# Attention loads moved to the GpSimd DMA queue, with a separate output staging tile for the gated latent attention result

A Trainium2 kernel in Tile, reviewed for correctness before it was run.

## The reference

~~~python
import jax, jax.numpy as jnp
from jax import lax
import numpy as np
D_MODEL = 1024
BATCH = 1
SEQ = 256
DEPTH = 1
DEC_BATCH = 1
DEC_SEQ = 2048
PAST_LEN = 256
GRID_W = 64
EPS = 1e-6
NEG_INF = -1e30
NA_HEADS = 8
NA_HEAD_DIM = 64
NA_WIDTH = NA_HEADS * NA_HEAD_DIM
NA_WIN_H = 8
NA_WIN_W = 16
NA_BAND_W = 2 * NA_WIN_W
LRU_WIDTH = 512
LRU_BLOCKS = 8
LRU_BLOCK = LRU_WIDTH // LRU_BLOCKS
LRU_CONV = 4
LRU_C = 8.0
CONV_WIDTH = 512
CONV_K = 3
SPLIT_SIZES = (NA_WIDTH,) * 4 + (LRU_WIDTH,) * 2 + (CONV_WIDTH,) * 4 + (D_MODEL,) * 3
IN_COLS = sum(SPLIT_SIZES)
SPLIT_IDX = tuple(np.cumsum(SPLIT_SIZES)[:-1].tolist())
kernel_name = 'hybrid_dit_natten_rglru_shortconv_step'
def _rmsnorm(x, g):
    x32 = x.astype(jnp.float32)
    y = x32 * lax.rsqrt(jnp.mean(x32 * x32, axis=-1, keepdims=True) + EPS)
    return y.astype(x.dtype) * g
def _dwconv(x, w, left, right):
    K = w.shape[0]
    L = x.shape[1]
    xp = jnp.pad(x, ((0, 0), (left, right), (0, 0)))
    y = w[0] * xp[:, 0:L]
    for j in range(1, K):
        y = y + w[j] * xp[:, j:j + L]
    return y
def _lin_combine(e1, e2):
    a1, b1 = e1
    a2, b2 = e2
    return a1 * a2, a2 * b1 + b2
def _rglru(u, wa, ba, wx, bx, lam, h0, reverse):
    bsz, L, W = u.shape
    ub = u.reshape(bsz, L, LRU_BLOCKS, LRU_BLOCK)
    r = jax.nn.sigmoid(jnp.einsum('blnj,njk->blnk', ub, wa).reshape(bsz, L, W) + ba)
    i = jax.nn.sigmoid(jnp.einsum('blnj,njk->blnk', ub, wx).reshape(bsz, L, W) + bx)
    log_a = (-LRU_C * r.astype(jnp.float32)) * jax.nn.softplus(-lam.astype(jnp.float32))
    a = jnp.exp(log_a)
    b = jnp.sqrt(-jnp.expm1(2.0 * log_a)) * (i * u).astype(jnp.float32)
    a_cum, h = lax.associative_scan(_lin_combine, (a, b), axis=1, reverse=reverse)
    if h0 is not None:
        h = h + a_cum * h0.astype(jnp.float32)[:, None, :]
    h_last = h[:, 0] if reverse else h[:, -1]
    return h.astype(u.dtype), h_last.astype(u.dtype)
def _context_attention(q, k, v):
    s = jnp.einsum('bqhd,bkhd->bhqk', q, k).astype(jnp.float32) * (NA_HEAD_DIM ** -0.5)
    p = jax.nn.softmax(s, axis=-1).astype(v.dtype)
    o = jnp.einsum('bhqk,bkhd->bqhd', p, v)
    return o.reshape(q.shape[0], q.shape[1], NA_WIDTH)
def _neighbourhood_attention(q, k, v, ctx_k, ctx_v, rpb):
    bsz, L, H, Dh = q.shape
    rows = L // GRID_W
    kh = min(NA_WIN_H, rows)
    kw, kb = NA_WIN_W, NA_BAND_W
    ncb = GRID_W // kw
    r = np.arange(rows)
    row_idx = np.clip(r - kh // 2, 0, rows - kh)[:, None] + np.arange(kh)[None, :]
    win_start = np.clip(np.arange(GRID_W) - kw // 2, 0, GRID_W - kw)
    q_col = (np.arange(ncb) * kw)[:, None] + np.arange(kw)[None, :]
    band_idx = np.clip(np.arange(ncb) * kw - kw // 2, 0, GRID_W - kb)[:, None] + np.arange(kb)[None, :]
    qs = win_start[q_col][:, :, None]
    col_valid = (band_idx[:, None, :] >= qs) & (band_idx[:, None, :] < qs + kw)
    row_off = row_idx - r[:, None] + NA_WIN_H - 1
    col_off = np.clip(band_idx[:, None, :] - q_col[:, :, None], 1 - kw, kw - 1) + kw - 1
    bias = rpb[:, row_off[:, None, None, :, None], col_off[None, :, :, None, :]].astype(jnp.float32)
    bias = jnp.where(col_valid[None, None, :, :, None, :], bias, NEG_INF)
    bias = jnp.transpose(bias, (1, 2, 0, 3, 4, 5)).reshape(rows, ncb, H, kw, kh * kb)
    ri = row_idx[:, None, :, None]
    ci = band_idx[None, :, None, :]
    k_band = k.reshape(bsz, rows, GRID_W, H, Dh)[:, ri, ci]
    v_band = v.reshape(bsz, rows, GRID_W, H, Dh)[:, ri, ci]
    q_blk = q.reshape(bsz, rows, ncb, kw, H, Dh)
    scale = Dh ** -0.5
    s_loc = jnp.einsum('brnqhd,brnikhd->brnhqik', q_blk, k_band).reshape(bsz, rows, ncb, H, kw, kh * kb)
    s_ctx = jnp.einsum('brnqhd,bchd->brnhqc', q_blk, ctx_k)
    s = jnp.concatenate([s_loc.astype(jnp.float32) * scale + bias,
                         s_ctx.astype(jnp.float32) * scale], axis=-1)
    p = jax.nn.softmax(s, axis=-1).astype(v.dtype)
    p_loc = p[..., :kh * kb].reshape(bsz, rows, ncb, H, kw, kh, kb)
    p_ctx = p[..., kh * kb:]
    o = (jnp.einsum('brnhqik,brnikhd->brnqhd', p_loc, v_band)
         + jnp.einsum('brnhqc,bchd->brnqhd', p_ctx, ctx_v))
    return o.reshape(bsz, L, H * Dh)
def _layer(x, cond, norm_g, w_mod, b_mod, w_in, na_rpb, lru_conv_w, lru_conv_b,
           lru_wa, lru_ba, lru_wx, lru_bx, lru_lam, conv_w, w_br_na, w_br_lru,
           w_br_conv, w_out, ctx_k=None, ctx_v=None, ctx_h=None):
    bsz, L, _ = x.shape
    shift, scale, gate = jnp.split(jax.nn.silu(cond) @ w_mod + b_mod, 3, axis=-1)
    xm = _rmsnorm(x, norm_g) * (1.0 + scale[:, None]) + shift[:, None]
    (q, k, v, g_na, u, g_lru, c_b, c_c, c_h, g_conv,
     m_na, m_lru, m_conv) = jnp.split(xm @ w_in, SPLIT_IDX, axis=-1)
    heads = (bsz, L, NA_HEADS, NA_HEAD_DIM)
    q, k, v = q.reshape(heads), k.reshape(heads), v.reshape(heads)
    is_ctx = ctx_k is None
    if is_ctx:
        o_na = _context_attention(q, k, v)
        h0_f, h0_b = None, None
    else:
        o_na = _neighbourhood_attention(q, k, v, ctx_k, ctx_v, na_rpb)
        h0_f, h0_b = ctx_h[:, 0], ctx_h[:, 1]
    u_f = _dwconv(u, lru_conv_w[0], LRU_CONV - 1, 0) + lru_conv_b[0]
    u_b = _dwconv(u, lru_conv_w[1], 0, LRU_CONV - 1) + lru_conv_b[1]
    h_f, hT_f = _rglru(u_f, lru_wa[0], lru_ba[0], lru_wx[0], lru_bx[0], lru_lam[0], h0_f, False)
    h_b, hT_b = _rglru(u_b, lru_wa[1], lru_ba[1], lru_wx[1], lru_bx[1], lru_lam[1], h0_b, True)
    o_conv = c_b * _dwconv(c_c * c_h, conv_w, CONV_K // 2, CONV_K - 1 - CONV_K // 2)
    merged = (jax.nn.sigmoid(m_na) * ((o_na * jax.nn.silu(g_na)) @ w_br_na)
              + jax.nn.sigmoid(m_lru) * (((h_f + h_b) * jax.nn.silu(g_lru)) @ w_br_lru)
              + jax.nn.sigmoid(m_conv) * ((o_conv * jax.nn.silu(g_conv)) @ w_br_conv))
    x = x + gate[:, None] * (merged @ w_out)
    if is_ctx:
        return x, k, v, jnp.stack([hT_f, hT_b], axis=1)
    return x
def setup_inputs(seed: int = 0) -> dict:
    key = jax.random.key(seed)
    ks = jax.random.split(key, 26)
    def nrm(i, shape, s):
        return jax.random.normal(ks[i], shape, jnp.float32) * s
    d = D_MODEL
    u = jax.random.uniform(ks[25], (DEPTH, 2, LRU_WIDTH), jnp.float32, 0.9, 0.999)
    a0 = u ** (1.0 / LRU_C)
    return {
        'x_prompt': nrm(0, (BATCH, SEQ, d), 1.0),
        'x_sample': nrm(1, (DEC_BATCH, DEC_SEQ, d), 1.0),
        'cache_k': nrm(2, (DEC_BATCH, DEPTH, PAST_LEN, NA_HEADS, NA_HEAD_DIM), 1.0),
        'cache_v': nrm(3, (DEC_BATCH, DEPTH, PAST_LEN, NA_HEADS, NA_HEAD_DIM), 1.0),
        'state_lru': nrm(4, (DEC_BATCH, DEPTH, 2, LRU_WIDTH), 0.5),
        'c': nrm(5, (DEC_BATCH, d), 1.0),
        'c_ctx': nrm(6, (d,), 1.0),
        'norm_g': 1.0 + nrm(7, (DEPTH, d), 0.02),
        'w_mod': nrm(8, (DEPTH, d, 3 * d), 0.5 * d ** -0.5),
        'b_mod': nrm(9, (DEPTH, 3 * d), 0.01),
        'w_in': nrm(10, (DEPTH, d, IN_COLS), d ** -0.5),
        'na_rpb': nrm(11, (DEPTH, NA_HEADS, 2 * NA_WIN_H - 1, 2 * NA_WIN_W - 1), 0.1),
        'lru_conv_w': nrm(12, (DEPTH, 2, LRU_CONV, LRU_WIDTH), LRU_CONV ** -0.5),
        'lru_conv_b': nrm(13, (DEPTH, 2, LRU_WIDTH), 0.01),
        'lru_wa': nrm(14, (DEPTH, 2, LRU_BLOCKS, LRU_BLOCK, LRU_BLOCK), LRU_BLOCK ** -0.5),
        'lru_ba': nrm(15, (DEPTH, 2, LRU_WIDTH), 0.01),
        'lru_wx': nrm(16, (DEPTH, 2, LRU_BLOCKS, LRU_BLOCK, LRU_BLOCK), LRU_BLOCK ** -0.5),
        'lru_bx': nrm(17, (DEPTH, 2, LRU_WIDTH), 0.01),
        'lru_lam': jnp.log(a0) - jnp.log1p(-a0),
        'conv_w': nrm(18, (DEPTH, CONV_K, CONV_WIDTH), CONV_K ** -0.5),
        'w_br_na': nrm(19, (DEPTH, NA_WIDTH, d), NA_WIDTH ** -0.5),
        'w_br_lru': nrm(20, (DEPTH, LRU_WIDTH, d), LRU_WIDTH ** -0.5),
        'w_br_conv': nrm(21, (DEPTH, CONV_WIDTH, d), CONV_WIDTH ** -0.5),
        'w_out': nrm(22, (DEPTH, d, d), d ** -0.5),
        'final_g': 1.0 + nrm(23, (d,), 0.02),
    }
def reference(x_prompt, x_sample, cache_k, cache_v, state_lru, c, c_ctx, norm_g, w_mod, b_mod,
              w_in, na_rpb, lru_conv_w, lru_conv_b, lru_wa, lru_ba, lru_wx, lru_bx, lru_lam,
              conv_w, w_br_na, w_br_lru, w_br_conv, w_out, final_g):
    xp, xs = x_prompt, x_sample
    cond_ctx = c_ctx[None, :]
    new_k, new_v, new_h = [], [], []
    for l in range(DEPTH):
        lw = (norm_g[l], w_mod[l], b_mod[l], w_in[l], na_rpb[l], lru_conv_w[l], lru_conv_b[l],
              lru_wa[l], lru_ba[l], lru_wx[l], lru_bx[l], lru_lam[l], conv_w[l],
              w_br_na[l], w_br_lru[l], w_br_conv[l], w_out[l])
        xp, k_l, v_l, h_l = _layer(xp, cond_ctx, *lw)
        new_k.append(k_l)
        new_v.append(v_l)
        new_h.append(h_l)
        xs = _layer(xs, c, *lw, cache_k[:, l], cache_v[:, l], state_lru[:, l])
    y_prompt = _rmsnorm(xp, final_g)
    y_sample = _rmsnorm(xs, final_g)
    new_cache_k = jnp.stack(new_k, axis=1)
    new_cache_v = jnp.stack(new_v, axis=1)
    new_state_lru = jnp.stack(new_h, axis=1)
    return (y_prompt, y_sample, new_cache_k, new_cache_v, new_state_lru)
_drawn_inputs = setup_inputs
def setup_inputs(seed=0):
    import zlib
    import numpy as np
    out = dict(_drawn_inputs(seed))
    spreads = {}
    factors = {'cache_k': 8.0,
     'cache_v': 6.846,
     'state_lru': 15.886,
     'norm_g': 3.039,
     'na_rpb': 200.0,
     'lru_ba': 38.034,
     'lru_bx': 29.165,
     'final_g': 25.234,
     'lru_conv_b': 3.539}
    for name, (base, spread) in spreads.items():
        noise = np.random.default_rng([zlib.crc32(name.encode()), seed]).standard_normal(out[name].shape)
        drawn = base * np.exp(spread * noise) if base else spread * noise
        out[name] = __import__('jax').numpy.asarray(drawn.astype(out[name].dtype))
    for name, factor in factors.items():
        out[name] = (out[name] * factor).astype(out[name].dtype)
    return out
~~~

## The kernel before

This version passed the check below.

Parts that the change does not touch are left out, as marked.

~~~python
from contextlib import ExitStack
import concourse.bass as bass
import concourse.tile as tile
from concourse import mybir
from concourse.masks import make_identity
F32 = mybir.dt.float32
BF16 = mybir.dt.bfloat16
F32R = mybir.dt.float32r
AF = mybir.ActivationFunctionType
ALU = mybir.AluOpType
AX = mybir.AxisListType
PSUM = bass.MemoryType.PSUM
P = 128
D = 1024
KD = 8
NCTX = 256
NLAT = 2048
T = NCTX + NLAT
ORDA, ORDB = (1, 2, 0), (3, 4)
CH = [(0, 256)] + [(256 + 512 * i, 512) for i in range(4)]
EPS = 1e-6
DEPTH, PB = 2, 5
NEG = -1e30
HEADS = 8
HD = 64
BS = (0, 8, 24, 32)
C_NG = 0
C_BM = 8
C_CW = 32
C_CB = 64
C_BA = 72
C_BX = 80
C_LAM = 88
C_ST = 96
C_KW = 104
C_C = 116
NPK = 132
def build(nc, tc, H):
    es = ExitStack()
    V, S, G, TE, SY = nc.vector, nc.scalar, nc.gpsimd, nc.tensor, nc.sync
    LD = [SY]
    def r2f(ap):
        return ap.bitcast(F32)
    def split(src, hi, lo, lo_eng=V):
        S.copy(hi, src)
        lo_eng.tensor_tensor(lo, src, r2f(hi), ALU.subtract)
    def rstd(st):
        V.tensor_scalar(st[:, 0], st[:, 0], 1.0 / D, EPS, ALU.mult, ALU.add)
# ... lines 49 to 56 left out
    def scratch(name, shape):
        return tc.dram_tile(shape, F32, name=name)
    d_q, d_k = scratch("d_q", [512, 2, T]), scratch("d_k", [HEADS, 2, HD, T])
    d_ck = scratch("d_ck", [HEADS, 2, HD, 256])
    d_v = scratch("d_v", [NCTX, 512])
    d_vb = scratch("d_vb", [HEADS, P, 8, 4, HD])
    d_gna = scratch("d_gna", [512, T])
    d_u = scratch("d_u", [512, T])
    d_glru = scratch("d_glru", [512, T])
    d_hf = scratch("d_hf", [512, T])
    d_z = scratch("d_z", [1536, T])
    d_sig = scratch("d_sig", [3072, T])
    d_mrg = scratch("d_mrg", [1024, T])
    d_gate = scratch("d_gate", [2, D])
    cp = es.enter_context(tc.tile_pool(name="cp", bufs=1))
    ident = cp.tile([P, P], F32, tag="ident", name="ident")
    make_identity(nc, ident)
    pk = cp.tile([P, NPK], F32, tag="pk", name="pk")
    SY.dma_start(pk, H["pk"])
    tiny = cp.tile([P, 1], F32, tag="tiny", name="tiny")
    G.memset(tiny, 1e-30)
    one = cp.tile([P, 1], F32, tag="one", name="one")
    G.memset(one, 1.0)
    sp2 = cp.tile([P, 8], F32, tag="sp2", name="sp2")
    nsp = cp.tile([P, 8], F32, tag="nsp", name="nsp")
    hba = cp.tile([P, 8], F32, tag="hba", name="hba")
    hbx = cp.tile([P, 8], F32, tag="hbx", name="hbx")
    shft = cp.tile([P, 8, 2], F32, tag="shft", name="shft")
    amod = cp.tile([P, 8, 2], F32, tag="amod", name="amod")
    sc = cp.tile([P, 8, 2], F32, tag="sc", name="sc")
    hst = cp.tile([P, 4], F32, tag="hst", name="hst")
    chl = cp.tile([P, 4], F32, tag="chl", name="chl")
    cbg = cp.tile([P, 4], F32, tag="cbg", name="cbg")
    zcl = cp.tile([P, 4], F32, tag="zcl", name="zcl")
    psA = es.enter_context(tc.tile_pool(name="psA", bufs=1, space=PSUM))
    def bank(name):
        return psA.tile([P, 512], F32, tag="bank", name=name, bufs=8)
    p1 = ExitStack()
    ep = p1.enter_context(tc.tile_pool(name="ep", bufs=2))
    wp = p1.enter_context(tc.tile_pool(name="wp", bufs=2))
    xp = p1.enter_context(tc.tile_pool(name="xp", bufs=1))
    x0s = ExitStack()
    x0p = x0s.enter_context(tc.tile_pool(name="x0p", bufs=1))
    XS = {1: "A", 2: "B", 3: "A", 4: "B", 0: "0"}
    xh, xl = {}, {}
    def new_x(ci):
        n = CH[ci][1]
        pool = x0p if ci == 0 else xp
        xh[ci] = pool.tile([P, KD, n], F32R, tag=f"xh{XS[ci]}", name=f"xh{ci}")
        xl[ci] = pool.tile([P, KD, n], F32R, tag=f"xl{XS[ci]}", name=f"xl{ci}")
    def load_w(m):
        hi = wp.tile([P, KD, P], F32R, tag="whi", name=f"whi{m}", bufs=3)
        lo = wp.tile([P, KD, P], F32R, tag="wlo", name=f"wlo{m}", bufs=3)
        for q in (0, 1):
            raw = wp.tile([P, 4, P], F32, tag="wraw", name=f"wraw{m}_{q}", bufs=4)
# ... lines 112 to 123 left out
    def ev_copy(dst, j):
        def f(ci, t0, n, ps):
            o = ep.tile([P, 512], F32, tag="ev", name="evc", bufs=3)
# ... lines 127 to 129 left out
    def ev_tanh(dst, j):
        def f(ci, t0, n, ps):
            o = ep.tile([P, 512], F32, tag="ev", bufs=3, name="evm")
# ... lines 133 to 135 left out
    def ev_silu(dst, j):
        def f(ci, t0, n, ps):
            t = ep.tile([P, 512], F32, tag="evt", name="evt")
            o = ep.tile([P, 512], F32, tag="ev", bufs=3, name="evs")
# ... lines 140 to 161 left out
    def load_x(pool, ci, bufs):
        t0, n = CH[ci]
        out = []
        for j in range(n // P):
            xt = pool.tile([P, D], F32, tag="xt", name=f"xt{ci}_{j}", bufs=bufs)
# ... lines 167 to 169 left out
    def prep(pool, ci, xts):
# ... lines 171 to 173 left out
        st = pool.tile([P, 4, 4], F32, tag="st", name=f"st{ci}", bufs=2)
        for j in range(nt):
            sq = pool.tile([P, D], BF16, tag="sqj", name=f"sqj{ci}_{j}", bufs=1)
# ... lines 177 to 181 left out
        for kk in range(KD):
# ... lines 183 to 185 left out
            tm = pool.tile([P, 512], F32, tag="tm", name=f"tm{ci}_{kk}", bufs=3)
# ... lines 187 to 189 left out
    with tc.tile_pool(name="p0", bufs=2) as p0:
        cc = pk[:, C_C : C_C + 16]
        scv = sc.rearrange("p k c -> p (k c)")
        th = p0.tile([P, 16], F32, tag="th", name="th")
# ... lines 194 to 196 left out
        wms = [xp.tile([P, 2, 2 * D], F32, tag=t, name=f"wm{t}") for t in ("xhB", "xlB")]
        wms += [p0.tile([P, 2, 2 * D], F32, tag="wm", name=f"wm{i}", bufs=2) for i in range(2)]
# ... lines 199 to 210 left out
        for i in range(4):
            mr_ = p0.tile([P, 512], F32, tag="tm", name=f"mrow{i}", bufs=3)
# ... lines 213 to 232 left out
        z = p0.tile([P, 8], F32, tag="z", name="z", bufs=1)
        w = p0.tile([P, 8], F32, tag="w", name="w", bufs=1)
        w2 = p0.tile([P, 8], F32, tag="w2", name="w2", bufs=1)
# ... lines 236 to 251 left out
    def values(order, side=None):
        with tc.tile_pool(name="vp", bufs=1, reuse_waits="tile") as vp:
            hi = vp.tile([P, KD, 512], F32R, tag="vhi", name="vhi")
            lo = vp.tile([P, KD, 512], F32R, tag="vlo", name="vlo")
            for k in range(KD):
                raw = vp.tile([P, 2, 256], F32, tag="vraw", name=f"vraw{k}", bufs=2)
                SY.dma_start(raw, H["w_v"][:, :, k, :].rearrange("h p c -> p h c"))
                split(raw.rearrange("p h c -> p (h c)"), hi[:, k, :], lo[:, k, :], G)
            for ci in order:
                t0, n = CH[ci]
                for j in range(n // P):
# ... lines 263 to 267 left out
                    o = ep.tile([P, 512], F32, tag="ev", bufs=3, name=f"vo{ci}_{j}")
                    S.copy(o, ps)
                    r0 = t0 + j * P
                    if ci == 0:
                        S.dma_start(d_v[r0 : r0 + P, :], o)
                        S.dma_start(H["o_v"][r0 : r0 + P, :], o)
                    else:
                        row = (r0 - NCTX) // 64
                        for r in (0, 1):
                            for b in range(4):
                                p0 = (row + r) % 4 * 32
                                (S if r else SY).dma_start(
                                    d_vb[:, p0 : p0 + 32, row // 4, b, :].rearrange("h c f -> c h f"),
                                    o[64 * r + BS[b] : 64 * r + BS[b] + 32, :].rearrange("c (h f) -> c h f", f=HD))
                    if side:
                        side.tick()
    deferred = []
    def key_out(eq, kc, j):
# ... lines 286 to 288 left out
        ko = eq.tile([P, 256], F32, tag="ko", name="ko", bufs=1)
# ... lines 290 to 292 left out
    def store_hilo(d, j, t0, n, hi, lo):
        for a, p, Q in ((0, hi, S), (1, lo, SY)):
            if d is d_q:
                Q.dma_start(d[j * P : (j + 1) * P, a, t0 : t0 + n], r2f(p[:, :n]))
                continue
            for b in (0, 1):
                Q.dma_start(d[2 * j + b, a, :, t0 : t0 + n], r2f(p[b * HD : (b + 1) * HD, :n]))
    def ev_hilo(eq, d, j, scale, keep):
        def f(ci, t0, n, ps):
            hi = eq.tile([P, 512], F32R, tag="evh", name="evh")
            lo = eq.tile([P, 512], F32R, tag="evl", name="evl")
            if scale != 1.0 and ci > 0:
                qo = ep.tile([P, 512], F32, tag="ev", bufs=3, name="qo")
# ... lines 306 to 308 left out
            else:
                S.activation(hi[:, :n], ps, AF.Copy, scale=scale)
                V.scalar_tensor_tensor(lo[:, :n], ps, scale, r2f(hi[:, :n]), ALU.mult, ALU.subtract)
            store_hilo(d, j, t0, n, hi, lo)
            if keep and ci == 0:
                kc = eq.tile([P, 256], F32, tag="kc", bufs=2, name="kc")
# ... lines 315 to 319 left out
    def gate_rows(eq):
        for hf in (0, 1):
            hs = slice(512 * hf, 512 * hf + 512)
            bg = ep.tile([P, 512], F32, tag="evt", name=f"bg{hf}")
# ... lines 324 to 326 left out
            for kk in range(KD + 1):
                if kk < KD:
                    wg = eq.tile([P, 512], F32, tag="wg", name=f"wg{hf}_{kk}", bufs=2)
# ... lines 330 to 336 left out
    def cached_keys(eq):
        for j in range(4):
            cr = ep.tile([P, 512], F32, tag="ev", bufs=3, name=f"cr{j}")
            SY.dma_start(cr[:, :256], H["ck"][j * P : (j + 1) * P, :])
            hi = eq.tile([P, 512], F32R, tag="evh", name="ckh")
            lo = eq.tile([P, 512], F32R, tag="evl", name="ckl")
            split(cr[:, :256], hi[:, :256], lo[:, :256], G)
            store_hilo(d_ck, j, 0, 256, hi, lo)
    def lru_steps(lp, second):
        for j in range(4):
            for dr in (0, 1):
                raw = lp.tile([P, 2, P], F32, tag="graw", name="graw")
                gh = lp.tile([P, 2, P], F32R, tag="gh", name="gh")
                gl = lp.tile([P, 2, P], F32R, tag="gl", name="gl")
# ... lines 351 to 355 left out
                for ci in order:
                    t0, n = CH[ci]
                    rows = slice(j * P, (j + 1) * P)
                    lo_lim, hi_lim = (0, 256) if ci == 0 else (256, T)
                    ut = lp.tile([P, 515], F32, tag="ut", name="ut", bufs=2)
# ... lines 361 to 364 left out
                    if b1 < a0 + n + 3:
                        G.memset(ut[:, b1 - a0 : n + 3], 0.0)
                    SY.dma_start(ut[:, b0 - a0 : b1 - a0], d_u[rows, b0:b1])
                    uf = lp.tile([P, 512], F32, tag="uf", name="uf", bufs=2)
                    def cw(tap):
                        c = C_CW + (dr * 4 + tap) * 4 + j
                        return pk[:, c : c + 1]
                    S.activation(uf[:, :n], ut[:, 0:n], AF.Identity, bias=pk[:, C_CB + pc : C_CB + pc + 1],
                                 scale=cw(0))
                    for tap in (1, 2, 3):
                        V.scalar_tensor_tensor(uf[:, :n], ut[:, tap : tap + n], cw(tap), uf[:, :n],
                                               ALU.mult, ALU.add)
                    uh = lp.tile([P, 512], F32R, tag="uh", name="uh")
                    ul = lp.tile([P, 512], F32R, tag="ul", name="ul")
# ... lines 379 to 381 left out
                    for gi in (0, 1):
# ... lines 383 to 386 left out
                        t = lp.tile([P, 512], F32, tag=f"tg{gi}", name="tg", bufs=2)
                        S.activation(t[:, :n], pg[:, :n], AF.Tanh,
                                     bias=(hba if gi == 0 else hbx)[:, pc : pc + 1], scale=0.5)
                        tg.append(t)
                    tr, ti = tg
                    ea = lp.tile([P, 512], F32, tag="ea", name="ea")
                    S.activation(ea[:, :n], tr[:, :n], AF.Exp, bias=nsp[:, pc : pc + 1],
                                 scale=nsp[:, pc : pc + 1])
                    S.activation(tr[:, :n], tr[:, :n], AF.Tanh, bias=sp2[:, pc : pc + 1],
                                 scale=sp2[:, pc : pc + 1])
                    sq = lp.tile([P, 512], F32, tag="sq", name="sq", bufs=2)
                    S.activation(sq[:, :n], tr[:, :n], AF.Sqrt, bias=tiny)
                    h = lp.tile([P, 512], F32, tag="h", name="h", bufs=2)
                    S.activation(ea[:, :n], ea[:, :n], AF.Identity, bias=one)
                    V.scalar_tensor_tensor(h[:, :n], tr[:, :n], 1.0, ea[:, :n], ALU.add, ALU.mult)
                    V.scalar_tensor_tensor(ea[:, :n], h[:, :n], 4.0, ea[:, :n], ALU.subtract, ALU.mult)
# ... lines 403 to 413 left out
                    if dr == 0:
                        V.tensor_tensor_scan(h[:, :n], tr[:, :n], sq[:, :n], init, ALU.mult, ALU.add)
                        last = h[:, n - 1 : n]
                        SY.dma_start(d_hf[rows, t0 : t0 + n], h[:, :n])
                        if ci == 2:
                            V.tensor_copy(hst[:, j : j + 1], last)
# ... lines 420 to 423 left out
                    if ci == 0:
                        SY.dma_start(H["o_st"][dr, rows].unsqueeze(1), last)
                    else:
                        prev = last
                    if dr == 1:
                        hf = lp.tile([P, 512], F32, tag="hf", name="hf")
                        sg = lp.tile([P, 512], F32, tag="sg", name="sg")
                        SY.dma_start(hf[:, :n], d_hf[rows, t0 : t0 + n])
                        SY.dma_start(sg[:, :n], d_glru[rows, t0 : t0 + n])
                        V.tensor_tensor(hf[:, :n], hf[:, :n], h[:, :n], ALU.add)
                        V.scalar_tensor_tensor(hf[:, :n], hf[:, :n], 0.5, sg[:, :n], ALU.mult, ALU.mult)
                        SY.dma_start(d_z[512 + j * P : 512 + (j + 1) * P, t0 : t0 + n], hf[:, :n])
    def conv_tiles(vc, j, order):
        tb = CH[order[0]][0] if 0 not in order else 0
        nb = sum(CH[ci][1] for ci in order)
        row = vc.tile([P, nb], F32, tag="row", name=f"row{j}_{order[0]}", bufs=1)
        edge = vc.tile([P, 2, 5], F32, tag="edge", name=f"edge{j}_{order[0]}", bufs=2)
# ... lines 441 to 447 left out
        def ev_h(ci, t0, n, ps):
# ... lines 449 to 454 left out
            if ci == 3:
                f = vc.tile([P, 1], F32, tag="fix", name=f"fix{j}", bufs=2)
                V.tensor_tensor(f, x[:, 0:1], kw(2), ALU.mult)
                V.scalar_tensor_tensor(f, f, cbg[:, j : j + 1], zcl[:, j : j + 1], ALU.mult, ALU.add)
                SY.dma_start(d_z[1024 + j * P : 1024 + (j + 1) * P, t0 - 1 : t0], f)
        def ev_b(ci, t0, n, ps):
            y = vc.tile([P, 512], F32, tag="y", name="y", bufs=2)
# ... lines 462 to 466 left out
                left = chl[:, j : j + 1] if ci == 3 else edge[:, 1, ci - 1 : ci]
                V.scalar_tensor_tensor(y[:, 0:1], left, kw(0), y[:, 0:1], ALU.mult, ALU.add)
            if ci in (1, 3):
                V.scalar_tensor_tensor(y[:, n - 1 : n], edge[:, 0, ci + 1 : ci + 2], kw(2),
                                       y[:, n - 1 : n], ALU.mult, ALU.add)
            if ci == 2:
                V.tensor_copy(cbg[:, j : j + 1], ps[:, n - 1 : n])
            V.tensor_tensor(x, y[:, :n], ps, ALU.mult)
        def ev_g(ci, t0, n, ps):
            t = ep.tile([P, 512], F32, tag="evt", name="evt")
            o = ep.tile([P, 512], F32, tag="ev", bufs=3, name="evz")
            S.activation(t[:, :n], ps, AF.Tanh, scale=0.5)
            V.scalar_tensor_tensor(o[:, :n], t[:, :n], 1.0, ps, ALU.add, ALU.mult)
            ne = n
            if ci == 2:
                V.scalar_tensor_tensor(cbg[:, j : j + 1], cbg[:, j : j + 1], 0.5, o[:, n - 1 : n],
                                       ALU.mult, ALU.mult)
                ne = n - 1
            V.scalar_tensor_tensor(o[:, :n], o[:, :n], 0.5, part(t0, n), ALU.mult, ALU.mult)
            if ci == 2:
                V.tensor_copy(zcl[:, j : j + 1], o[:, n - 1 : n])
            SY.dma_start(d_z[1024 + j * P : 1024 + (j + 1) * P, t0 : t0 + ne], o[:, :ne])
        return [(28 + j, ev_c), (32 + j, ev_h), (24 + j, ev_b), (36 + j, ev_g)]
    AT, PRE = [None], []
    def attend1(nm, qs, keys, bias, nloc):
        nk = nloc + 256
        p = PRE.pop() if PRE else AT[0].tile([P, 736], F32, tag="p", name=f"p{nm}", bufs=4)
        st = AT[0].tile([P, 4], F32, tag="ast", name=f"ast{nm}", bufs=8)
        sc_ = bank(f"sc{nm}")
        for i in (0, 1):
            TE.matmul(sc_[:, :256], qs[i], keys[-1], start=(i == 0), stop=(i == 1))
        if nloc:
            sl = bank(f"sl{nm}")
            for i in (0, 1):
                TE.matmul(sl[:, :nloc], qs[i], keys[0], start=(i == 0), stop=(i == 1))
        V.tensor_scalar(p[:, nloc:nk], sc_[:, :256], 1.0, None, ALU.mult, ALU.max, accum_out=st[:, 0:1])
        if nloc:
            V.tensor_tensor_reduce(p[:, :nloc], sl[:, :nloc], bias, 1.0, st[:, 0:1], ALU.add, ALU.max,
                                   st[:, 1:2])
            mx = st[:, 1:2]
        else:
            mx = st[:, 0:1]
        V.tensor_scalar(st[:, 2:3], mx, -1.0, None, ALU.mult)
        S.activation(p[:, :nk], p[:, :nk], AF.Exp, bias=st[:, 2:3], accum_out=st[:, 3:4])
        V.reciprocal(st[:, 3:4], st[:, 3:4])
        V.tensor_scalar(p[:, :nk], p[:, :nk], st[:, 3:4], None, ALU.mult)
        return p
    def attend2(nm, p, pv, oap):
        pT = AT[0].tile([P, 640], F32, tag="pT", name=f"pT{nm}", bufs=4)
        base, todo = 0, []
        for bi, part in enumerate(pv):
            tb = bank(f"t{bi}{nm}")
            off = 0
            for c0, v, keys, q0, q1 in part:
                w = q1 - q0
                TE.transpose(tb[:, off : off + w], p[q0:q1, c0 : c0 + P], ident[q0:q1, q0:q1])
                todo.append((oap(q0, q1), v[:keys], pT[:keys, base + off : base + off + w]))
                off += w
            S.copy(pT[:, base : base + off], tb[:, :off])
            base += off
        return todo
    def attend3(todos):
        for i in range(max(len(x) for x in todos)):
            for todo in todos:
                if i < len(todo):
                    o, lhsT, rhs = todo[i]
                    TE.matmul(o, lhsT, rhs, start=(i == 0), stop=(i == len(todo) - 1))
    pend, tpd = [], []
    def unit(nm, qs, keys, bias, pv, oap, nloc, fin=None):
        p = attend1(nm, qs, keys, bias, nloc)
        pend.append((nm, p, pv, oap, fin))
        if len(pend) > DEPTH:
            advance()
    def advance():
        if pend:
            old = pend.pop(0)
            tpd.append((attend2(*old[:4]), old[4]))
        if len(tpd) > 2 or (tpd and not pend):
            two = [tpd.pop(0) for _ in range(min(2, len(tpd)))]
            attend3([todo for todo, _ in two])
            for _, fin in two:
                if fin:
                    fin()
    def flush():
        while pend or tpd:
            advance()
            yield
    def rows(h):
        return slice(h * HD, h * HD + HD)
    def twice(h, t0, n):
        return d_q[rows(h), :, t0 : t0 + n].unsqueeze(0).broadcast_to([2, HD, 2, n])
    def prompt_steps(pp, first_loads):
        ts = {}
        def load(h):
            qp = pp.tile([P, 2, 256], F32R, tag="qp", name=f"qp{h}")
            kp = pp.tile([P, 256], F32R, tag="ck", name=f"kp{h}")
            sp = pp.tile([HD, 256], F32, tag="sp", name=f"sp{h}", bufs=3)
            SY.dma_start(r2f(qp), twice(h, 0, 256))
            SY.dma_start(r2f(kp), d_k[h, :, :, 0:256].rearrange("a p n -> (a p) n"))
            SY.dma_start(sp, d_gna[rows(h), 0:256])
            ts[h] = qp, kp, sp
        load(0)
        vpr = pp.tile([P, 2, 512], F32, tag="vpr", name="vpr", bufs=1)
        SY.dma_start(vpr, d_v[0:256, :].rearrange("(a p) c -> p a c", p=P))
        for _ in range(8):
            yield
        for h in range(HEADS):
            if h == 1:
                first_loads()
            if h + 1 < HEADS:
                load(h + 1)
            qp, kp, sp = ts.pop(h)
            o = bank(f"op{h}")
            def fin(sp=sp, o=o, h=h):
                for a in range(2):
                    V.scalar_tensor_tensor(sp[:, a * P : (a + 1) * P], o[a * HD : a * HD + HD, a * P : (a + 1) * P],
                                           0.5, sp[:, a * P : (a + 1) * P], ALU.mult, ALU.mult)
                SY.dma_start(d_z[rows(h), 0:256], sp)
            for a in range(2):
                def oap(q0, q1, a=a, o=o):
                    return o[a * HD : a * HD + HD, a * P + q0 : a * P + q1]
                unit(f"p{h}_{a}", [qp[:, i, a * P : (a + 1) * P] for i in (0, 1)], [kp], None,
                     [[(c * P, vpr[:, c, rows(h)], P, 0, P) for c in range(2)]], oap, 0,
                     fin if a == 1 else None)
                yield
    GR = [(0, 0, 11, 0), (1, 4, 15, 1), (2, 12, 15, 1), (3, 20, 12, 2)]
    FULL = {0: [(0, 0, P), (1, 0, P), (2, 64, P)], 3: [(1, 0, P), (2, 0, P), (0, 0, 64)]}
    MID = [(1, 0, P), (2, 0, P), (0, 0, 64), (3, 64, P)]
    def latent_steps(at, gs):
        cv = at.tile([P, 2, 512], F32, tag="cv", name=f"cv{gs[0]}", bufs=1)
        row0 = GR[gs[0]][1]
        nrows = GR[gs[-1]][1] + GR[gs[-1]][2] - row0
        nrow_max = max(GR[g][2] for g in gs)
        nq = (nrows + 3) // 4
        heads, groups, bias = {}, {}, {}
        def load_head(h):
            kd = at.tile([P, nrows * 64], F32R, tag="kd", name=f"kd{row0}_{h}")
            t0 = 256 + row0 * 64
            SY.dma_start(r2f(kd), d_k[h, :, :, t0 : t0 + nrows * 64].rearrange("a p n -> (a p) n"))
            ck = at.tile([P, 256], F32R, tag="ck", name=f"ck{row0}_{h}")
            SY.dma_start(r2f(ck), d_ck[h].rearrange("a p n -> (a p) n"))
            heads[h] = [kd, ck, None]
        def load_values(h):
            vb = at.tile([P, nq, 4, HD], F32, tag="vb", name=f"vb{row0}_{h}")
            SY.dma_start(vb, d_vb[h][:, row0 // 4 : row0 // 4 + nq])
            heads[h][2] = vb
        def load_group(g, h):
            _, _, nrow, bi = GR[g]
            qs = at.tile([P, 2, 512], F32R, tag="qs", name=f"qs{g}_{h}")
            SY.dma_start(r2f(qs), twice(h, 256 + 512 * g, 512))
            if (bi, h) not in bias:
                bt = at.tile([P, 3, nrow_max * 32], F32, tag="bt", name=f"bt{bi}_{h}")
                SY.dma_start(bt[:, :, : nrow * 32], H[f"bias{bi}"][h])
                bias[bi, h] = bt
            sg = at.tile([HD, 512], F32, tag="sg", name=f"sg{g}_{h}", bufs=5)
            SY.dma_start(sg, d_gna[rows(h), 256 + 512 * g : 768 + 512 * g])
            groups[g, h] = qs, bias[bi, h], sg
        jobs = [(g, h) for h in range(HEADS) for g in gs]
        def first_loads():
            load_head(0)
            load_group(*jobs[0])
            SY.dma_start(cv, H["cv"].rearrange("(a p) c -> p a c", p=P))
            load_values(0)
        return first_loads, latent_units(at, jobs, heads, groups, cv, row0, load_head, load_group, load_values)
    def latent_units(at, jobs, heads, groups, cv, row0, load_head, load_group, load_values):
        for ji, (g, h) in enumerate(jobs):
            (kd, ck, vb), (qs, bt, sg) = heads[h], groups.pop((g, h))
            _, kr0, nrow, _ = GR[g]
            nloc = nrow * 32
            o = bank(f"o{h}_{g}")
            ov = o.rearrange("p (r c) -> p r c", c=64)
            kv = kd[:, (kr0 - row0) * 64 : (kr0 - row0 + nrow) * 64].rearrange("p (r c) -> p r c", c=64)
            q0_ = (kr0 - row0) // 4
            def fin(o=o, sg=sg, g=g, h=h):
                for a in (0, 1):
                    ga, oa = (x.rearrange("p (r b c) -> p r b c", b=4, c=16)[:, :, a::2, :]
                              for x in (sg, o[a * HD : a * HD + HD]))
                    V.scalar_tensor_tensor(ga, oa, 0.5, ga, ALU.mult, ALU.mult)
                SY.dma_start(d_z[rows(h), 256 + g * 512 : 256 + (g + 1) * 512], sg)
            nxt = jobs[ji + 1] if ji + 1 < len(jobs) else None
            for b in range(4):
                def oap(q0, q1, b=b, ov=ov):
                    h0 = b % 2 * HD
                    return ov[h0 : h0 + HD, q0 // 16 : q1 // 16, 16 * b : 16 * b + 16]
                pv = []
                for c, q0, q1 in FULL.get(g, MID):
                    keys = min(4, nrow - 4 * c) * 32
                    pv.append((c * P, vb[:, q0_ + c, b, :], keys, q0, q1))
                for c in range(2):
                    pv.append((nloc + c * P, cv[:, c, rows(h)], P, 0, P))
                fu = [x for x in pv if x[4] - x[3] == P]
                hv = [x for x in pv if x[4] - x[3] < P]
                pv = [fu[:3] + hv[:1], fu[3:] + hv[1:]] if len(hv) == 2 else [fu, hv]
                ct = (0, 1, 1, 2)[b]
                unit(f"{h}_{g}_{b}", [qs[:, i, b * P : (b + 1) * P] for i in (0, 1)],
                     [kv[:, :, BS[b] : BS[b] + 32], ck], bt[:, ct, :nloc], pv, oap, nloc,
                     fin if b == 3 else None)
                if nxt and b == 0:
                    if nxt[1] != h:
                        load_head(nxt[1])
                    load_group(*nxt)
                if nxt and b == 3:
                    if nxt[1] != h:
                        load_values(nxt[1])
                yield
    def chain(*gens):
        for g in gens:
            yield from g
    dense([(16 + j, ev_copy(d_u, j)) for j in (2, 3)] +
          [(20 + j, ev_silu(d_glru, j)) for j in range(4)], ORDA)
    values(ORDA)
    with tc.tile_pool(name="eq", bufs=2, reuse_waits="tile") as eq, \
            tc.tile_pool(name="vcA", bufs=2, reuse_waits="tile") as vc, \
            tc.tile_pool(name="lp", bufs=1, reuse_waits="tile") as lp:
        lru = Side(lru_steps(lp, False), 17 / 84)
        gr = Side(gate_rows(eq), 1)
        dense([(j, ev_hilo(eq, d_q, j, 0.125, False)) for j in range(4)], ORDA,
              Side(iter(lambda: (lru.tick(), gr.tick()), None), 1))
        cached_keys(eq)
        dense([(4 + j, ev_hilo(eq, d_k, j, 1.0, True)) for j in range(4)], ORDA,
              Side(iter(lambda: (lru.tick(), gr.tick()), None), 1))
        gr.drain()
        while deferred:
            key_out(eq, *deferred.pop(0))
        dense([(12 + j, ev_silu(d_gna, j)) for j in range(4)], ORDA, lru)
        for j in range(4):
            dense(conv_tiles(vc, j, ORDA), ORDA, lru)
        lru.drain()
    with tc.tile_pool(name="atA", bufs=2, reuse_waits="tile") as at:
        AT[0] = at
        first_loads, units = latent_steps(at, [0])
        side = Side(chain(prompt_steps(at, first_loads), units, flush()), 60 / 60)
        dense([(40 + m, ev_tanh(d_sig, m)) for m in range(20)], ORDA, side)
        side.drain()
    with tc.tile_pool(name="pb", bufs=2, reuse_waits="tile") as pb:
        xb = load_x(pb, 3, 8)
        dense([(60 + m, ev_tanh(d_sig, 20 + m)) for m in range(2)], ORDA)
        ws = [(load_w(62 + m), 62 + m, ev_tanh(d_sig, 22 + m)) for m in range(2)]
        for w, m, e in ws:
            w_in_chunk(m, w, 1, e)
        prep(pb, 3, xb)
        xb = load_x(pb, 4, 8)
        for w, m, e in ws:
            w_in_chunk(m, w, 2, e)
        prep(pb, 4, xb)
        for w, m, e in ws:
            w_in_chunk(m, w, 0, e)
        ws = [(load_w(16 + j), 16 + j, ev_copy(d_u, j)) for j in range(2)]
        for ci in ORDB:
            for w, m, e in ws:
                w_in_chunk(m, w, ci, e)
    x0s.close()
    dense([(16 + j, ev_copy(d_u, j)) for j in (2, 3)], ORDB)
    with tc.tile_pool(name="lpB", bufs=1, reuse_waits="tile") as lp:
        lru = Side(lru_steps(lp, True), 25 / 76)
        dense([(20 + j, ev_silu(d_glru, j)) for j in range(4)], ORDB, lru)
        values(ORDB, lru)
        with tc.tile_pool(name="vcB", bufs=2, reuse_waits="tile") as vc, \
                tc.tile_pool(name="eqB", bufs=2, reuse_waits="tile") as eq:
            dense([(j, ev_hilo(eq, d_q, j, 0.125, False)) for j in range(4)] +
                  [(4 + j, ev_hilo(eq, d_k, j, 1.0, False)) for j in range(4)] +
                  [(12 + j, ev_silu(d_gna, j)) for j in range(4)], ORDB, lru)
            for j in range(4):
                dense(conv_tiles(vc, j, ORDB), ORDB, lru)
        dense([(40 + m, ev_tanh(d_sig, m)) for m in range(2)], ORDB, lru)
        lru.drain()
    with tc.tile_pool(name="atB", bufs=2, reuse_waits="tile") as at:
        AT[0] = at
        PRE.append(at.tile([P, 736], F32, tag="p", name="p_first", bufs=4))
        first_loads, units = latent_steps(at, [1, 2, 3])
        first_loads()
        dense([(40 + m, ev_tanh(d_sig, m)) for m in (2, 3)], ORDB)
        side = Side(chain(units, flush()), 101 / 27)
        dense([(40 + m, ev_tanh(d_sig, m)) for m in range(4, 18)], ORDB, side)
        side.drain()
    wbs = ExitStack()
    wb = wbs.enter_context(tc.tile_pool(name="wb", bufs=1, side="right", reuse_waits="tile"))
    wbh, wbl = {}, {}
    for k in (8, 9, 10, 11, 4, 5, 6, 7, 0, 1, 2, 3):
        wbh[k] = wb.tile([P, D], F32R, tag=f"wbh{k}", name=f"wbh{k}")
        wbl[k] = wb.tile([P, D], F32R, tag=f"wbl{k}", name=f"wbl{k}")
    def load_wb(k):
        for hf in (0, 1):
            raw = ep.tile([P, 512], F32, tag="wbr", name=f"wbraw{k}_{hf}", bufs=2)
# ... lines 751 to 759 left out
    wor = es.enter_context(tc.tile_pool(name="wor", bufs=1, reuse_waits="tile"))
    m0h = wor.tile([P, KD, P], F32R, tag="m0h", name="m0h")
    m0l = wor.tile([P, KD, P], F32R, tag="m0l", name="m0l")
    def load_m0():
        m0 = wor.tile([P, KD, P], F32, tag="m0", name="m0")
# ... lines 765 to 768 left out
    def load_wo(k, old):
        woh[k] = wb.tile([P, D], F32R, tag=f"wbh{old}", name=f"woh{k}")
        wol[k] = wb.tile([P, D], F32R, tag=f"wbl{old}", name=f"wol{k}")
        raw = wor.tile([P, D], F32, tag="wraw", name=f"woraw{k}", bufs=2)
        SY.dma_start(raw, H["w_out"][k])
        split(raw, woh[k], wol[k], G if k % 2 else V)
    with tc.tile_pool(name="zp", bufs=2, reuse_waits="tile") as zp:
        for c in (0, 1, 2, 3, 4):
# ... lines 777 to 781 left out
            for br in (2, 1, 0):
                zr = zp.tile([P, 4, 512], F32, tag="zraw", name=f"zr{c}_{br}", bufs=1)
                zh = zp.tile([P, 4, 512], F32R, tag="zh", name=f"zh{c}_{br}", bufs=3)
                zl = zp.tile([P, 4, 512], F32R, tag="zl", name=f"zl{c}_{br}", bufs=3)
                SY.dma_start(zr[:, :, :n], d_z[br * 512 : (br + 1) * 512, cs].rearrange("(k p) t -> p k t", p=P))
                for k in range(4):
                    split(zr[:, k, :n], zh[:, k, :n], zl[:, k, :n])
                for m in range(8):
                    t = zp.tile([P, 512], F32, tag="acc" if br == 2 else "tg", name=f"tg{c}_{br}_{m}",
# ... lines 791 to 807 left out
    with tc.tile_pool(name="op", bufs=2, reuse_waits="tile") as op:
        def load_m(t0, n):
            mh = op.tile([P, KD, 256], F32R, tag="mh", name=f"mh{t0}")
            ml = op.tile([P, KD, 256], F32R, tag="ml", name=f"ml{t0}")
            mr = op.tile([P, KD, 256], F32, tag="mr", name=f"mr{t0}")
# ... lines 813 to 817 left out
        gb = op.tile([P, 2, D], F32, tag="gb", name="gb", bufs=1)
# ... lines 819 to 821 left out
        fg = op.tile([P, D], F32, tag="fg", name="fg", bufs=1)
        SY.dma_start(fg, H["fg"].broadcast_to([P, D]))
        mh, ml = m0h, m0l
        for t1, n1 in [(0, P), (P, P)] + [(256 * c, 256) for c in range(1, T // 256)]:
            if t1:
                mh, ml = nxt if t1 == P else load_m(t1, n1)
            for j in range(n1 // P):
                t0 = t1 + j * P
                end = t0 + P == T
                xt = op.tile([P, D], F32, tag="xt2", name=f"xt2{t0}")
                SY.dma_start(xt, H["x"][t0 : t0 + P, :])
                y = op.tile([P, D], F32, tag="y2", name=f"y2{t0}")
                st = op.tile([P, 4, 1], F32, tag="st2", name=f"st2{t0}")
# ... lines 835 to 856 left out
_OUTS = [("y_p", (256, 1024)), ("y_s", (2048, 1024)), ("o_k", (256, 512)), ("o_v", (256, 512)),
         ("o_st", (2, 512))]
def layout(i):
# ... lines 860 to 886 left out
    a["w_br"] = f(np.concatenate([i["w_br_na"][0], i["w_br_lru"][0], i["w_br_conv"][0]]).reshape(12, 128, D))
    a["ck"] = f(i["cache_k"][0, 0].transpose(1, 2, 0).reshape(512, 256))
    a["cv"] = f(i["cache_v"][0, 0].reshape(256, 512))
    rpb = i["na_rpb"][0]
    for nm, g, kr0, nrow in (("bias0", 0, 0, 11), ("bias1", 1, 4, 15), ("bias2", 3, 20, 12)):
        r = (8 * g + np.arange(8))[:, None, None, None]
        kr = (kr0 + np.arange(nrow))[None, None, :, None]
        s0 = np.clip(r - 4, 0, 24)
        out = np.full((8, 8, 16, 3, nrow, 32), NEG, np.float32)
        for ct, b in enumerate((0, 1, 3)):
            qc = (16 * b + np.arange(16))[None, :, None, None]
# ... lines 898 to 902 left out
            out[:, idx[0], idx[1], ct, idx[2], idx[3]] = rpb[:, ir[idx], ic[idx]]
        a[nm] = f(out.reshape(8, 128, 3, nrow * 32))
    return a
def kernel(**inputs):
# ... lines 907 to 911 left out
    H = {}
    for k, a in arrays.items():
        H[k] = nc.dram_tensor(k, a.shape, mybir.dt.from_np(a.dtype), kind="ExternalInput").ap()
    for k, shape in _OUTS:
        H[k] = nc.dram_tensor(k, shape, F32, kind="ExternalOutput").ap()
# ... lines 917 to 923 left out
~~~

## The change

The change takes the attention loads (queries, keys, cached keys, values, bias and gate rows) off the sync queue and issues them from GpSimd, so that loads held back by a busy slot no longer sit in front of weight loads and result stores on one sequencer. The gated product is written to a new two-slot tile `zt` instead of over the gate tile `sg`. A gate slot is then free as soon as VectorE has read it, which lets `sg` shrink from five slots to three at the same SBUF cost.

~~~diff
--- before.py
+++ after.py
@@ -560,15 +560,15 @@
         def load(h):
             qp = pp.tile([P, 2, 256], F32R, tag="qp", name=f"qp{h}")
             kp = pp.tile([P, 256], F32R, tag="ck", name=f"kp{h}")
             sp = pp.tile([HD, 256], F32, tag="sp", name=f"sp{h}", bufs=3)
-            SY.dma_start(r2f(qp), twice(h, 0, 256))
-            SY.dma_start(r2f(kp), d_k[h, :, :, 0:256].rearrange("a p n -> (a p) n"))
-            SY.dma_start(sp, d_gna[rows(h), 0:256])
+            G.dma_start(r2f(qp), twice(h, 0, 256))
+            G.dma_start(r2f(kp), d_k[h, :, :, 0:256].rearrange("a p n -> (a p) n"))
+            G.dma_start(sp, d_gna[rows(h), 0:256])
             ts[h] = qp, kp, sp
         load(0)
         vpr = pp.tile([P, 2, 512], F32, tag="vpr", name="vpr", bufs=1)
-        SY.dma_start(vpr, d_v[0:256, :].rearrange("(a p) c -> p a c", p=P))
+        G.dma_start(vpr, d_v[0:256, :].rearrange("(a p) c -> p a c", p=P))
         for _ in range(8):
             yield
         for h in range(HEADS):
             if h == 1:
@@ -601,32 +601,32 @@
         heads, groups, bias = {}, {}, {}
         def load_head(h):
             kd = at.tile([P, nrows * 64], F32R, tag="kd", name=f"kd{row0}_{h}")
             t0 = 256 + row0 * 64
-            SY.dma_start(r2f(kd), d_k[h, :, :, t0 : t0 + nrows * 64].rearrange("a p n -> (a p) n"))
+            G.dma_start(r2f(kd), d_k[h, :, :, t0 : t0 + nrows * 64].rearrange("a p n -> (a p) n"))
             ck = at.tile([P, 256], F32R, tag="ck", name=f"ck{row0}_{h}")
-            SY.dma_start(r2f(ck), d_ck[h].rearrange("a p n -> (a p) n"))
+            G.dma_start(r2f(ck), d_ck[h].rearrange("a p n -> (a p) n"))
             heads[h] = [kd, ck, None]
         def load_values(h):
             vb = at.tile([P, nq, 4, HD], F32, tag="vb", name=f"vb{row0}_{h}")
-            SY.dma_start(vb, d_vb[h][:, row0 // 4 : row0 // 4 + nq])
+            G.dma_start(vb, d_vb[h][:, row0 // 4 : row0 // 4 + nq])
             heads[h][2] = vb
         def load_group(g, h):
             _, _, nrow, bi = GR[g]
             qs = at.tile([P, 2, 512], F32R, tag="qs", name=f"qs{g}_{h}")
-            SY.dma_start(r2f(qs), twice(h, 256 + 512 * g, 512))
+            G.dma_start(r2f(qs), twice(h, 256 + 512 * g, 512))
             if (bi, h) not in bias:
                 bt = at.tile([P, 3, nrow_max * 32], F32, tag="bt", name=f"bt{bi}_{h}")
-                SY.dma_start(bt[:, :, : nrow * 32], H[f"bias{bi}"][h])
+                G.dma_start(bt[:, :, : nrow * 32], H[f"bias{bi}"][h])
                 bias[bi, h] = bt
-            sg = at.tile([HD, 512], F32, tag="sg", name=f"sg{g}_{h}", bufs=5)
-            SY.dma_start(sg, d_gna[rows(h), 256 + 512 * g : 768 + 512 * g])
+            sg = at.tile([HD, 512], F32, tag="sg", name=f"sg{g}_{h}", bufs=3)
+            G.dma_start(sg, d_gna[rows(h), 256 + 512 * g : 768 + 512 * g])
             groups[g, h] = qs, bias[bi, h], sg
         jobs = [(g, h) for h in range(HEADS) for g in gs]
         def first_loads():
             load_head(0)
             load_group(*jobs[0])
-            SY.dma_start(cv, H["cv"].rearrange("(a p) c -> p a c", p=P))
+            G.dma_start(cv, H["cv"].rearrange("(a p) c -> p a c", p=P))
             load_values(0)
         return first_loads, latent_units(at, jobs, heads, groups, cv, row0, load_head, load_group, load_values)
     def latent_units(at, jobs, heads, groups, cv, row0, load_head, load_group, load_values):
         for ji, (g, h) in enumerate(jobs):
@@ -637,13 +637,14 @@
             ov = o.rearrange("p (r c) -> p r c", c=64)
             kv = kd[:, (kr0 - row0) * 64 : (kr0 - row0 + nrow) * 64].rearrange("p (r c) -> p r c", c=64)
             q0_ = (kr0 - row0) // 4
             def fin(o=o, sg=sg, g=g, h=h):
+                zt = at.tile([HD, 512], F32, tag="zt", name=f"zt{g}_{h}")
                 for a in (0, 1):
-                    ga, oa = (x.rearrange("p (r b c) -> p r b c", b=4, c=16)[:, :, a::2, :]
-                              for x in (sg, o[a * HD : a * HD + HD]))
-                    V.scalar_tensor_tensor(ga, oa, 0.5, ga, ALU.mult, ALU.mult)
-                SY.dma_start(d_z[rows(h), 256 + g * 512 : 256 + (g + 1) * 512], sg)
+                    za, ga, oa = (x.rearrange("p (r b c) -> p r b c", b=4, c=16)[:, :, a::2, :]
+                                  for x in (zt, sg, o[a * HD : a * HD + HD]))
+                    V.scalar_tensor_tensor(za, oa, 0.5, ga, ALU.mult, ALU.mult)
+                SY.dma_start(d_z[rows(h), 256 + g * 512 : 256 + (g + 1) * 512], zt)
             nxt = jobs[ji + 1] if ji + 1 < len(jobs) else None
             for b in range(4):
                 def oap(q0, q1, b=b, ov=ov):
                     h0 = b % 2 * HD
~~~

## The check

The check is the build for the chip, then a run in the instruction-level simulator with its race detector on. The run must end, and the outputs must be finite and agree with the reference within bounds. The ways it can end:

A. it passes
B. a data race: two accesses to the same memory (SBUF, PSUM or DRAM) that nothing orders, a PSUM bank conflict among them
C. a semaphore race: a wait that different increments can meet, or an increment or clear that is not ordered with a wait and can change what the wait sees
D. deadlock or hang: instructions wait on each other for ever, whether the build finds the cycle, the simulator stops, or the run times out
E. NaN or inf turns up in an output or on the way
F. wrong values: finite, but they differ from the reference by more than the check allows
G. a read of memory that was never written or still holds another tile's data, or an access out of bounds
H. the build refuses the kernel: no space, an operand or instruction that the hardware rules do not allow, or a check of the builder such as low-precision accumulation
I. the chip stops the program with an error

## The review, before the run

**Gate tile `sg`, now three slots.** This is the first place where a slot deadlock could appear.
- `unit` runs with `DEPTH` 2 and `advance` retires pairs once `len(tpd) > 2`. Unit u is therefore retired by the call for unit u+4 (u even) or u+3 (u odd).
- The last unit of job j, number 4j+3, gets its `fin` at unit 4j+6. The gate of job j+1 is loaded after unit 4j.
- The order is: sg0, sg1 after unit 0, sg2 after unit 4, fin0 at unit 6, sg3 after unit 8. At most three are live, and the fourth load comes after `fin0` in the code.
- In `atA`, 16 prompt units come first. That is even, so the pairing keeps its parity. `flush()` empties both lists before `atB`.

**`zt`, two slots (pool default).** The two VectorE writes cover blocks `a::2` for a = 0 and 1, so all of 8×4×16 = 512 columns are written before the store reads them. zt2 waits for the store of zt0, which is issued on `SY` and depends on nothing issued later. There is no cycle and no unwritten byte.

**SBUF space.** `atA` is tight. With `xp`, `wp`, `ep`, `x0p` and the constants at about 129 KiB and the attention tags at about 77 KiB, it reaches roughly 206 of 208 KiB. The change removes 2×2 KiB of `sg` and adds 2×2 KiB of `zt`, a net of zero. The same holds in `atB`, near 198 KiB.

**Queue legality.** The Trainium skill's DMA page ties transpose to the hardware queues, and casts and accumulation to GpSimd. These loads do none of the three: `r2f(qp)`, `r2f(kd)` and `r2f(ck)` make both sides F32. No load touches PSUM. The widest transfers are a few hundred descriptors (`qs` 128×2 runs of 2 KiB, `bt` 128×3 runs), far from a ring limit. The broadcast in `twice` repeats only a source.

**DRAM ordering.** `d_q`, `d_k`, `d_ck`, `d_v`, `d_vb` and `d_gna` are `tc.dram_tile` scratch written by DMAs from `S` and `SY`. Tile derives the waits from access history and does not rely on sharing a queue. The skill's DMA page says a shared queue does not order a read after a write anyway, so leaving `SY` loses no protection.

**GpSimd as an in-order stream.** GpSimd also computes some of the `lo` halves, so a load waiting for a slot could sit ahead of a weight split. The sharpest case is tag `ck`, two slots, shared by `kp` and `ck`.
- At h = 1, `first_loads()` takes the slot of kp0 and keeps it until latent head 0 ends.
- kp2 must then wait for units 2 and 3 to read kp1. Unit 3 is traced after another dense chunk.
- The same wait existed on `SY`, which also carried raw loads, and that version built and ran. The scheduler places other ready work first, so the emitted order still respects slot releases.

For `sp`, sp3 waits for fin0, which is traced in the same step by unit 4. No dense work lies between them.

**PSUM.** Bank tags and matmul groups are unchanged. `fin` still has one PSUM input (`oa`) and one SBUF input (`ga`). Only the output address differs.

**Numerics.** The product is the same `0.5 * o * gate` in the same order. Only the destination changes.

**Other reads.** `sg` is now read-only after its load. `zt` names are unique, since g is 0 in `atA` and 1 to 3 in `atB`. `at` is a parameter of `latent_units`, so the closure in `fin` resolves.

The place deserving least trust is the GpSimd stream during prompt attention, where slot-blocked loads share an in-order sequencer with weight splits. A second, smaller doubt is whether hidden setup code restricts GpSimd DMA. The near-208 KiB footprint suggests the usual descriptor scratch is reserved.

Chances: A 0.86, B 0.03, C 0.01, D 0.04, E 0.005, F 0.01, G 0.01, H 0.03, I 0.005.

Forecast: A

## The result

The version passed the check. It also gave the right result on a Trainium2 chip.

## Which parts matter

Each of these was run through the same check:

- the change without its part at lines 564 to 566 (from `SY.dma_start(r2f(qp), twice(h, 0, 256))`) of the kernel before: passed the check
- the change without its part at lines 605 to 607 (from `SY.dma_start(r2f(kd), d_k[h, :, :, t0 : t0 + nrows * 64].rearrange("a `) of the kernel before: passed the check
- the change without its part at lines 616 to 622 (from `SY.dma_start(r2f(qs), twice(h, 256 + 512 * g, 512))`) of the kernel before: was refused by the build ("ValueError: Not enough space for pool "atA" with 80.5 kb per partition, max_allocated=0 in MemoryType.SB. There was 80.3125 kb per partition left /   Pool allocated at kernel.py:696 /   line 919, in kernel: build(nc, tc, H)")

## Why

**SBUF space is the margin that a run decides.** A `[HD, 512]` F32 slot costs 2 KiB per partition.
- The tags of `atA` can be added up. `p` takes 11776 bytes, `pT` 10240, `qp` 4096, `ck` 2048, `sp` 3072, `vpr` 4096 and `cv` 4096.
- Then `kd` takes 5632, `vb` 6144, `qs` 8192, `bt` 8448, and `sg` with `bufs=3` 6144. The new `zt` takes 4096.
- With 256 bytes for `ast` (eight slots of 32 bytes, the size that matches the tool message) the sum is 78336 bytes, or 76.5 KiB.

The run that kept `bufs=5` was refused with "Not enough space for pool "atA" with 80.5 kb per partition" against 80.3125 kb left. That is exactly two more slots, and it misses by 192 bytes. The version before also needed 76.5 KiB, with five `sg` slots and no `zt`. A two-slot `zt` therefore needs `sg` to give up at least one slot; adding the tile alone breaks the build.

**Three gate slots suffice.** With `DEPTH` 2 and `if len(tpd) > 2`, units 2k and 2k+1 are retired in the call for unit 2k+4. Counting latent units from 0 within a phase, job 0 ends with unit 3, so its `fin` is traced in unit 6.
- The gate of job 1 is loaded after unit 0, that of job 2 after unit 4 and that of job 3 after unit 8.
- At most three gates are live, and the load that needs the first slot again follows `fin` of job 0 in code order.
- The 16 prompt units before the latent ones in `atA` keep the parity.

With two slots the load for job 2, traced in unit 4's step, would stand before its holder's last reader, traced in unit 6. Whether that stalls or deadlocks was not run.

**The output tile is fully written and safely reused.** The two passes with `a::2` cover blocks 0, 2 and 1, 3, which is all 512 columns, before the `SY.dma_start` of `zt`. Writing only one `a` would have left columns unwritten and then stored them (not run). A `zt` slot is freed by its store on `SY`, which waits for the VectorE writes and for its turn on that queue.

**Scratch tensors read from another queue stay ordered.** `d_q`, `d_k`, `d_ck`, `d_v`, `d_vb` and `d_gna` are `tc.dram_tile` tensors, so Tile orders each load after its recorded writers, whichever engine issues it. The Trainium skill's page "DMA: Bandwidth & Descriptors" says that sharing a queue does not order a read after a write, so leaving `SY` gave up nothing. The pass with the race detector on agrees.

**The loads are legal on GpSimd.** They neither cast nor transpose, because `r2f` makes both sides F32, and none touches PSUM.

**Slot-blocked loads in the GpSimd stream.** `kp` and `ck` share the two-slot tag `ck`, and `first_loads()` runs at `h == 1`. The waits exist on either queue. The version with the `qp`, `kp` and `sp` loads back on `SY` passed, and so did the one with the `kd` and `ck` loads back on `SY`.

**Not settled.** The refused run put back the queue of `qs`, `bt` and `sg` together with the slot count. It says nothing about those loads staying on `SY`. No run shows whether the move made the kernel faster, and none tried two or four gate slots.

## On a chip

A simulator pass leaves open how loads with software-generated descriptors behave on silicon. Here the version also gave the right result on a Trainium2 chip; no timing is shown.

## The review in hindsight

The forecast was right. The deciding step was the unit count: "At most three are live, and the fourth load comes after `fin0` in the code." It gave the smaller `sg` a reason in the code. The argument "The same wait existed on `SY`" addressed the other doubt, the blocked loads on tag `ck`, which the review still trusted least; the pass and the two partial runs that passed fit it.

The space item was also right in substance. "The change removes 2×2 KiB of `sg` and adds 2×2 KiB of `zt`, a net of zero" is exactly what the refused run shows from the other side. Its margin was a little low: it put the attention tags at "about 77 KiB" and the total at "roughly 206 of 208 KiB", while the tags come to 76.5 KiB against 80.3125 kb left. The real margin was about 3.8 KiB rather than about 2. That did not affect the verdict.

## What to carry to other kernels

When a change adds a staging tile and shrinks another tag, treat the two as one budget and add up the pool in bytes: here the new tile without the smaller tag missed by 192 bytes. Before accepting fewer slots, count the live tiles through the software pipeline and check that the load that reuses a slot follows the last reader of the old tile in code order, or that this reader does not depend on the load, directly or through other work. When loads move to another DMA queue, check that the new queue can do them (a cast or an accumulate needs GpSimd, a plain DMA transpose needs SP or ACT), and look for the completion waits, since a shared queue never ordered a read after a write.
